# A change to a kernel

A Trainium2 kernel in raw Bass for eight cores. Each change is traced through the code before it is run; then its result is given, and at the end why.

## The reference

~~~python
import jax, jax.numpy as jnp
from jax import lax
import numpy as np
D_MODEL = 1024
BATCH = 8
SEQ = 8192
DEPTH = 1
EPS = 1e-6
D_FF = 2816
A_WIDTH = 1024
A_GROUPS = 8
A_GROUP_DIM = A_WIDTH // A_GROUPS
A_CHUNK = 128
B_HEADS = 4
B_KEY_DIM = D_MODEL // 2
B_VAL_DIM = D_MODEL
B_HEAD_K = B_KEY_DIM // B_HEADS
B_HEAD_V = B_VAL_DIM // B_HEADS
B_GATE_RANK = 16
B_GATE_TAU = 16.0
B_CHUNK = 64
IN_SIZES = (A_WIDTH, A_WIDTH,
            B_KEY_DIM, B_KEY_DIM,
            B_VAL_DIM, B_VAL_DIM,
            B_GATE_RANK,
            2 * D_MODEL)
D_IN = sum(IN_SIZES)
kernel_name = "hybrid_gmlp_gla_macaron_block"
def _rmsnorm(x, g):
    xf = x.astype(jnp.float32)
    y = xf * lax.rsqrt(jnp.mean(xf * xf, axis=-1, keepdims=True) + EPS)
    return (y * g.astype(jnp.float32)).astype(x.dtype)
def _layernorm(x, g, b):
    xf = x.astype(jnp.float32)
    mu = jnp.mean(xf, axis=-1, keepdims=True)
    var = jnp.mean(jnp.square(xf - mu), axis=-1, keepdims=True)
    y = (xf - mu) * lax.rsqrt(var + EPS)
    return (y * g.astype(jnp.float32) + b.astype(jnp.float32)).astype(x.dtype)
def _swiglu(x, w_in, w_out):
    a, b = jnp.split(x @ w_in, 2, axis=-1)
    return (jax.nn.silu(a) * b) @ w_out
def _split(z, sizes):
    idx = [int(i) for i in np.cumsum(sizes)[:-1]]
    return jnp.split(z, idx, axis=-1)
def _gmlp_mixer(u, v, ln_g, ln_b, w_s, b_s):
    bsz, s, _ = u.shape
    u = jax.nn.gelu(u, approximate=False)
    v = _layernorm(jax.nn.gelu(v, approximate=False), ln_g, ln_b)
    v = v.reshape(bsz, s // A_CHUNK, A_CHUNK, A_GROUPS, A_GROUP_DIM)
    mask = jnp.tril(jnp.ones((A_CHUNK, A_CHUNK), dtype=bool))
    ws = jnp.where(mask[None], w_s, jnp.zeros_like(w_s))
    sp = jnp.einsum('gij,bnjgc->bnigc', ws, v) + b_s.T[None, None, :, :, None]
    return u * sp.reshape(bsz, s, A_WIDTH)
def _gla_mixer(q, k, v, r, a_lr, w_alpha, b_alpha, head_g):
    bsz, s, _ = q.shape
    n = s // B_CHUNK
    f32 = jnp.float32
    log_a = jax.nn.log_sigmoid((a_lr @ w_alpha + b_alpha).astype(f32)) / B_GATE_TAU
    def heads(t, d):
        return t.astype(f32).reshape(bsz, n, B_CHUNK, B_HEADS, d).transpose(0, 3, 1, 2, 4)
    qh = heads(q, B_HEAD_K) * (B_HEAD_K ** -0.5)
    kh = heads(k, B_HEAD_K)
    vh = heads(v, B_HEAD_V)
    bcum = jnp.cumsum(heads(log_a, B_HEAD_K), axis=3)
    b_mid = bcum[:, :, :, B_CHUNK // 2 - 1:B_CHUNK // 2, :]
    b_last = bcum[:, :, :, -1, :]
    q_in = qh * jnp.exp(bcum - b_mid)
    k_in = kh * jnp.exp(b_mid - bcum)
    scores = jnp.einsum('bhnik,bhnjk->bhnij', q_in, k_in)
    cmask = jnp.tril(jnp.ones((B_CHUNK, B_CHUNK), dtype=bool))
    scores = jnp.where(cmask, scores, 0.0)
    o_intra = jnp.einsum('bhnij,bhnjv->bhniv', scores, vh)
    q_out = qh * jnp.exp(bcum)
    k_st = kh * jnp.exp(b_last[:, :, :, None, :] - bcum)
    decay = jnp.exp(b_last)
    def step(state, xs):
        qn, kn, vn, dn = xs
        o = jnp.einsum('bhik,bhkv->bhiv', qn, state)
        state = dn[..., None] * state + jnp.einsum('bhjk,bhjv->bhkv', kn, vn)
        return state, o
    s0 = jnp.zeros((bsz, B_HEADS, B_HEAD_K, B_HEAD_V), f32)
    xs = (jnp.moveaxis(q_out, 2, 0), jnp.moveaxis(k_st, 2, 0),
          jnp.moveaxis(vh, 2, 0), jnp.moveaxis(decay, 2, 0))
    _, o_inter = lax.scan(step, s0, xs)
    o = o_intra + jnp.moveaxis(o_inter, 0, 2)
    o = o.transpose(0, 2, 3, 1, 4).reshape(bsz, s, B_HEADS, B_HEAD_V)
    o = o * lax.rsqrt(jnp.mean(o * o, axis=-1, keepdims=True) + EPS) * head_g.astype(f32)
    o = o.reshape(bsz, s, B_VAL_DIM).astype(v.dtype)
    return o * jax.nn.silu(r)
def setup_inputs(seed: int = 0) -> dict:
    key = jax.random.key(seed)
    ks = iter(jax.random.split(key, 32))
    L = DEPTH
    def w(shape, fan_in):
        return jax.random.normal(next(ks), shape, jnp.float32) * fan_in ** -0.5
    def gain(shape):
        return 1.0 + 0.1 * jax.random.normal(next(ks), shape, jnp.float32)
    def small(shape, scale):
        return scale * jax.random.normal(next(ks), shape, jnp.float32)
    return {
        "x": jax.random.normal(next(ks), (BATCH, SEQ, D_MODEL), jnp.float32),
        "ffn1_norm": gain((L, D_MODEL)),
        "ffn1_w_in": w((L, D_MODEL, 2 * D_FF), D_MODEL),
        "ffn1_w_out": w((L, D_FF, D_MODEL), D_FF),
        "mix_norm": gain((L, D_MODEL)),
        "w_in": w((L, D_MODEL, D_IN), D_MODEL),
        "b_gate": small((L, 2 * D_MODEL), 0.1),
        "a_ln_gain": gain((L, A_WIDTH)),
        "a_ln_bias": small((L, A_WIDTH), 0.02),
        "a_w_s": w((L, A_GROUPS, A_CHUNK, A_CHUNK), A_CHUNK),
        "a_b_s": gain((L, A_GROUPS, A_CHUNK)),
        "b_w_alpha": w((L, B_GATE_RANK, B_KEY_DIM), B_GATE_RANK),
        "b_b_alpha": small((L, B_KEY_DIM), 0.5),
        "b_head_norm": gain((L, B_HEADS, B_HEAD_V)),
        "w_proj_a": w((L, A_WIDTH, D_MODEL), A_WIDTH),
        "w_proj_b": w((L, B_VAL_DIM, D_MODEL), B_VAL_DIM),
        "w_o": w((L, D_MODEL, D_MODEL), D_MODEL),
        "ffn2_norm": gain((L, D_MODEL)),
        "ffn2_w_in": w((L, D_MODEL, 2 * D_FF), D_MODEL),
        "ffn2_w_out": w((L, D_FF, D_MODEL), D_FF),
        "final_norm": gain((D_MODEL,)),
    }
def reference(x, ffn1_norm, ffn1_w_in, ffn1_w_out, mix_norm, w_in, b_gate,
              a_ln_gain, a_ln_bias, a_w_s, a_b_s, b_w_alpha, b_b_alpha, b_head_norm,
              w_proj_a, w_proj_b, w_o, ffn2_norm, ffn2_w_in, ffn2_w_out, final_norm):
    for l in range(DEPTH):
        x = x + 0.5 * _swiglu(_rmsnorm(x, ffn1_norm[l]), ffn1_w_in[l], ffn1_w_out[l])
        h = _rmsnorm(x, mix_norm[l])
        z = h @ w_in[l]
        u_a, v_a, q_b, k_b, v_b, r_b, alr_b, g = _split(z, IN_SIZES)
        gate_a, gate_b = jnp.split(jax.nn.sigmoid(g + b_gate[l]), 2, axis=-1)
        y_a = _gmlp_mixer(u_a, v_a, a_ln_gain[l], a_ln_bias[l], a_w_s[l], a_b_s[l]) @ w_proj_a[l]
        y_b = _gla_mixer(q_b, k_b, v_b, r_b, alr_b, b_w_alpha[l], b_b_alpha[l],
                         b_head_norm[l]) @ w_proj_b[l]
        x = x + (gate_a * y_a + gate_b * y_b) @ w_o[l]
        x = x + 0.5 * _swiglu(_rmsnorm(x, ffn2_norm[l]), ffn2_w_in[l], ffn2_w_out[l])
    return _rmsnorm(x, final_norm)
~~~

## The kernel

This version passes the check below. Parts that the changes do not touch are left out, as marked.

~~~python
import bisect
import numpy as np
from contextlib import ExitStack
import concourse.bass as bass
import concourse.mybir as mybir
from concourse.bass_utils import run_bass_kernel_spmd
F32 = mybir.dt.float32
BF16 = mybir.dt.bfloat16
AF = mybir.ActivationFunctionType
ALU = mybir.AluOpType
D = 1024
DFF = 2816
NF = DFF // 128
T = 512
# ... lines 15 to 25 left out
class PT:
    __slots__ = ("bank", "ops", "left")
    def __init__(self):
        self.bank = None
        self.ops = []
        self.left = 0
class Op:
    __slots__ = ("eng", "fn", "deps", "idx", "signal", "sigidx", "dma", "sem", "semval",
                 "cost", "lat", "tab", "dcost", "order", "start", "end", "alloc", "pts", "prio")
class Prog:
# ... lines 36 to 44 left out
    def add(self, eng, fn, reads=(), writes=(), dma_sem=None, cost=100, lat=0, tab=None, dcost=0,
            alloc=(), after=(), prio=None):
        i = len(self.ops)
        deps = set(after)
        for k in reads:
            w = self.lw.get(k)
            if w is not None:
                deps.add(w)
        for k in writes:
            w = self.lw.get(k)
            if w is not None:
                deps.add(w)
            r = self.rd.get(k)
            if r:
                deps.update(r)
        for k in writes:
            self.lw[k] = i
            self.rd[k] = []
        for k in reads:
            if k in self.rd:
                self.rd[k].append(i)
            else:
                self.rd[k] = [i]
        deps.discard(i)
        op = Op()
        op.eng, op.fn, op.deps, op.idx = eng, fn, deps, i
        op.signal, op.sigidx = False, -1
        op.dma = dma_sem is not None
        op.sem, op.semval = dma_sem, 0
        op.cost, op.lat, op.tab, op.dcost = cost, lat, tab, dcost
        op.order = -1
        op.start = op.end = 0
        op.alloc = list(alloc)
        op.pts = {k for k in list(reads) + list(writes) if isinstance(k, PT)}
        op.prio = i if prio is None else prio
        for p in op.pts:
            p.ops.append(i)
            p.left += 1
        self.ops.append(op)
        return i
# ... lines 85 to 253 left out
    def emit(self, nc, es):
# ... lines 255 to 257 left out
        for e in self.ENGS:
            n = self.sig_cnt[e] // EPOCH + 1
            eng_sems[e] = [es.enter_context(nc.semaphore(f"e_{e}_{k}")) for k in range(n)]
# ... lines 261 to 298 left out
        def _(e):
            run("pe", e)
        @block.scalar
        def _(e):
            run("act", e)
        @block.vector
        def _(e):
            run("dve", e)
        @block.gpsimd
        def _(e):
            run("pool", e)
        @block.sync
        def _(e):
# ... lines 312 to 317 left out
def build_nc(n_tok=SEQ):
    assert n_tok % T == 0
    n_pass = n_tok // T
    nc = bass.Bass("TRN2", target_bir_lowering=False, dynamic_dma_scratch_size=8192)
    P = Prog()
    es = ExitStack()
    def dram_in(name, shape):
        return nc.dram_tensor(name, list(shape), F32, kind="ExternalInput").ap()
# ... lines 326 to 339 left out
    y_d = nc.dram_tensor("y", [n_pass, 128, 8, T], F32, kind="ExternalOutput").ap()
    x2_d = nc.dram_tensor("s_x2", [128, 8, T], F32, kind="Internal").ap()
    w_scr = {k: nc.dram_tensor("s_" + k, list(v.shape[:-1]) + [v.shape[-1] + 64], BF16,
                               kind="Internal").ap()[:, :, 0:v.shape[-1]] for k, v in w_src.items()}
# ... lines 344 to 354 left out
    class Buf:
        def __init__(self, start, dt, chunk, shift=0):
            self.g, self.dt, self.n = at_g[start] + shift if isinstance(start, str) else start, dt, chunk
            self.size = chunk * (4 if dt is F32 else 2) // 1024
        def ap(self, c=0, k=1):
            if self.dt is F32:
                o = self.g * 256 + c * self.n
                return arena[:, o:o + k * self.n]
            o = self.g * 512 + c * self.n
            return arena_b[:, o:o + k * self.n]
        def key(self, c=0, k=1):
            a = self.g + c * self.size
            return [("A", i) for i in range(a, a + k * self.size)]
    X = [Buf("x0", F32, T), Buf("x1", F32, T), Buf("EE", F32, T)]
    H = [Buf("h0", BF16, T), Buf("h1", BF16, T), Buf("u", BF16, T, 44)]
# ... lines 370 to 379 left out
    EE = Buf("EE", F32, T)
# ... lines 381 to 386 left out
    RS = [Buf("rstd", F32, T), Buf("tabA", F32, T), Buf("tabA", F32, T, 2)]
# ... lines 388 to 392 left out
    RING = [Buf(at_g["ring"] + 8 * i, BF16, 4096) for i in range(NRING)]
# ... lines 394 to 397 left out
    ones_b = sb("ones_b", (128, 128), BF16)
    smask = sb("smask", (128, T), F32)
    cols = sb("cols", (128, 96), F32)
# ... lines 401 to 403 left out
    CN_F1, CN_MX, CN_F2, CN_FIN, CN_BG, CN_HG = 0, 8, 16, 24, 32, 48
# ... lines 405 to 415 left out
    def pa(p, a=0, z=512):
        return ps[p.bank][:, a:z]
# ... lines 418 to 424 left out
    state = {"at": 0, "wcnt": 0, "hold": ()}
    def next_at():
        state["at"] += 1
        return state["at"] % 4
    def pe(items, reads, writes, n=512, start=True, stop=True, alloc=(), after=()):
        items = [(o, list(pp)) for o, pp in items]
        k = sum(len(pp) for _, pp in items)
        def fn(e):
            ins = None
            for o, pp in items:
                m = len(pp)
                oa = o()
                for i, (l, r) in enumerate(pp):
                    ins = e.matmul(oa, l, r, start=start and i == 0, stop=stop and i == m - 1)
            return ins
        return P.add("pe", fn, reads, writes, cost=c_mm(n, k), lat=PE_LAT, alloc=alloc, after=after)
    def act(fn, reads, writes, n=512, k=1, tab=None, cost=None, after=()):
        return P.add("act", fn, reads, writes, cost=cost or c_act(n, k), lat=75, tab=tab, after=after)
    def dve(fn, reads, writes, n=512, k=1, fast=1):
        return P.add("dve", fn, reads, writes, cost=c_dve(n, k, fast), lat=90)
    def pool(fn, reads, writes, cost):
        return P.add("pool", fn, reads, writes, cost=cost, lat=60)
    DMA_PLAIN, DMA_CAST = 1 / 345.0, 1 / 280.0
    def dma(eng, out, in_, reads, writes, sem, nbytes, cast=False, after=()):
        return P.add(eng, lambda e: e.dma_start(out=out, in_=in_), reads, writes, dma_sem=sem,
                     cost=550 if eng == "pool" else 60, dcost=nbytes * (DMA_CAST if cast else DMA_PLAIN),
                     after=after)
    bg = []
    def step(n=1):
        for _ in range(min(n, len(bg))):
            bg.pop(0)()
    def flush():
        step(len(bg))
    seen = set()
    def next_slot():
# ... lines 460 to 466 stand in the diff
        buf, q = (RING[slot], f"{slot}") if dst is None else (dst, f"e{dst.g}")
        d = buf.ap()[:, 0:n]
# ... lines 469 to 479 stand in the diff
        for g in range(4):
            loads.append(dma("sp", WST.ap(g), w_src[kind][j][:, g * 1024:(g + 1) * 1024], [], WST.key(g),
                             f"wst{g}", 524288))
# ... lines 483 to 488 stand in the diff
            after=after)
    def convert(name, after):
        i = MW[name]
        seen.add(("mw", i))
        dma("pool", w_scr["mw"][i], w_src["mw"][i], [], [("scr", "mw", i)], f"cv{i}", 2097152, cast=True, after=after)
    def convert_p(j, after):
        i = MW[f"p{j}"]
        seen.add(("mw", i))
        src, scr = w_src["mw"][i], w_scr["mw"][i]
        pst = Buf("EE", F32, 2048, 8 * (j % 2))
        half = Buf("at", BF16, 2048, 4 * (j % 2))
        dma("pool", scr[:, 0:2048], src[:, 0:2048], [], [("scr", "mw", i, 0)], f"pc{j}", 1048576, cast=True,
            after=after)
        dma("sp", pst.ap(), src[:, 2048:4096], [], pst.key(), f"ps{j % 2}", 1048576, after=after if j < 2 else ())
        for kc in range(8):
            act(lambda e, kc=kc: e.activation(
                out=half.ap()[:, kc * 256:(kc + 1) * 256], in_=pst.ap()[:, kc * 256:(kc + 1) * 256],
                func=AF.Copy, scale=cols[:, CN_HG + kc:CN_HG + kc + 1]),
                pst.key() + [("cols",)], half.key(), n=256)
        dma("sp", scr[:, 2048:4096], half.ap(), half.key(), [("scr", "mw", i)], f"pw{j % 2}", 524288)
    def stream_p(j):
        i = MW[f"p{j}"]
        slot = next_slot()
        seen.add(("mw", i))
        src = w_src["mw"][i]
        half = Buf(RING[slot].g, BF16, 2048)
        pst = Buf("B", F32, 2048, 8 * (j % 2))
        dma("pool", half.ap(0), src[:, 0:2048], [], half.key(0), f"pc{slot}", 1048576, cast=True,
            after=state["hold"])
        dma("sp", pst.ap(), src[:, 2048:4096], [], pst.key(), f"ps{j % 2}", 1048576, after=state["hold"])
        def scale(e):
# ... lines 520 to 534 left out
        slot = stream("mw", MW[name], after=state["hold"] if new and name != "g0" else ())
# ... lines 536 to 545 left out
    def setup():
# ... lines 547 to 576 left out
        v(lambda e: e.tensor_scalar(out=bgh, in0=cols[:, CN_BG:CN_BG + 16], scalar1=0.5,
                                    scalar2=None, op0=ALU.mult), [("cols",)], [("bgh",)], n=16)
        v(lambda e: e.tensor_scalar(out=nba, in0=cols[:, CN_BA:CN_BA + 4], scalar1=-1.0,
                                    scalar2=None, op0=ALU.mult), [("cols",)], [("nba",)], n=16)
# ... lines 581 to 583 left out
        def wsm32(e):
            ins = None
            for g in range(8):
                ins = e.tensor_tensor(out=wm[:, g * 128:(g + 1) * 128], in0=wst_st[:, g * 128:(g + 1) * 128],
                                      in1=u_st, op=ALU.mult)
            return ins
        v(wsm32, k_ws + k_u, k_wm, n=2000)
        pp = [PT(), PT()]
        for part in range(3):
# ... lines 593 to 595 left out
            for half in range(2):
                pe([(lambda p=pp[half]: pa(p), [(ones_b[:], hi[:, half * 512:(half + 1) * 512])])],
                   [("ones",)] + k_hi, [pp[half]], start=part == 0, stop=part == 2,
                   alloc=[pp[half]] if part == 0 else ())
        def tabf(e):
            ins = None
            for g in range(8):
                ins = e.scalar_tensor_tensor(
                    out=TABA.ap()[:, g * 128:(g + 1) * 128], in0=pa(pp[g // 4], (g % 4) * 128, (g % 4 + 1) * 128),
                    scalar=cols[:, CN_LB + g:CN_LB + g + 1], in1=bs_st[:, g * 128:(g + 1) * 128],
                    op0=ALU.mult, op1=ALU.add)
            return ins
        v(tabf, pp + [("cols",)] + k_bs, TABA.key(), n=2000)
    def setup_state():
# ... lines 610 to 620 stand in the diff
    def rstd_of(p, r):
        act(lambda e: e.activation(out=RS[r].ap(), in_=pa(p), func=AF.Ln, bias=eps_c, scale=1.0 / D),
            [p, ("cols",)], RS[r].key(), tab=TAB_EXP)
        act(lambda e: e.activation(out=RS[r].ap(), in_=RS[r].ap(), func=AF.Exp, scale=-0.5),
            RS[r].key(), RS[r].key(), tab=TAB_EXP)
    def norm_head(r=0, ns=0, quick=False):
        if not quick:
            acc = NSETS[ns][1]
            dve(lambda e: e.tensor_reduce(out=nrm[:, 0:16], in_=acc.ap().rearrange("p (b t) -> p b t", t=32),
                                          axis=mybir.AxisListType.X, op=ALU.add, apply_transpose=True),
                acc.key(), [("nrm", 0)])
            def gather(e):
                ins = None
                for q in range(1, 4):
                    ins = e.tensor_copy(out=nrm[0:32, 16 * q:16 * q + 16], in_=nrm[32 * q:32 * q + 32, 0:16])
                return ins
            dve(gather, [("nrm", 0)], [("nrm", 1)], n=30, k=3)
            dve(lambda e: e.tensor_reduce(out=nrm[0:32, 64:80],
                                          in_=nrm[0:32, 0:64].rearrange("p (q b) -> p b q", q=4),
                                          axis=mybir.AxisListType.X, op=ALU.add),
                [("nrm", 0), ("nrm", 1)], [("nrm", 2)], n=64)
            sm = nrm[0:32, 64:80]
            pool(lambda e: e.tensor_scalar(out=sm, in0=sm, scalar1=1.0 / D, scalar2=EPS, op0=ALU.mult, op1=ALU.add),
                 [("nrm", 2)], [("nrm", 2)], 240)
            pool(lambda e: e.tensor_tensor(out=sm, in0=sm, in1=neg16[0:32, :], op=ALU.pow),
                 [("nrm", 2), ("negh",)], [("nrm", 2)], 3000)
            def spread(e):
                ins = None
                for q in range(1, 4):
                    ins = e.tensor_copy(out=nrm[32 * q:32 * q + 32, 64:80], in_=sm)
                return ins
            dve(spread, [("nrm", 2)], [("nrm", 3)], n=30, k=3)
            dve(lambda e: e.transpose(out=RS[r].ap(), in_=nrm[:, 64:80].unsqueeze(2).to_broadcast([128, 16, 32])),
                [("nrm", 2), ("nrm", 3)], RS[r].key())
            return
        p = PT()
        pe([(lambda: pa(p), [(ones_b[:], SQB.ap())])], [("ones",)] + SQB.key(), [p], alloc=[p])
        rstd_of(p, r)
    def norm_finish(b, cn, hb=None, r=0, ns=0, quick=False):
        def one(c):
            src = X[b].ap(c)
            dst, key = (src, X[b].key(c)) if hb is None else (H[hb].ap(c), H[hb].key(c))
            dve(lambda e: e.scalar_tensor_tensor(
                out=dst, in0=src, scalar=cols[:, cn + c:cn + c + 1], in1=RS[r].ap(), op0=ALU.mult, op1=ALU.mult),
                X[b].key(c) + RS[r].key() + [("cols",)], key, n=560)
        return [lambda: norm_head(r, ns, quick)] + [lambda c=c: one(c) for c in range(8)]
    def raw_in(b, cn, hb, c, eng):
        g = cols[:, cn + c:cn + c + 1]
        if eng == "act":
            act(lambda e: e.activation(out=H[hb].ap(c), in_=X[b].ap(c), func=AF.Copy, scale=g),
                X[b].key(c) + [("cols",)], H[hb].key(c), n=560)
        else:
# ... lines 673 to 689 stand in the diff
            kk = [k for x in keys[a:z] for k in x]
            last = pe([(lambda a=a, z=z: pa(p), pairs[a:z])], wkeys + kk, [p], start=a == 0, stop=z == len(pairs),
                      alloc=[p] if a == 0 else ())
        return last
    def HK(hb):
        return [H[hb].key(c) for c in range(8)]
    def ffn_evict(ba, bb, B, c, r):
        i = next_at()
        if r is None:
            act(lambda e: e.activation(out=AT.ap(i), in_=pa(ba), func=AF.Silu), [ba], AT.key(i), tab=TAB_SILU)
            dve(lambda e: e.tensor_tensor(out=B.ap(c), in0=pa(bb), in1=AT.ap(i), op=ALU.mult),
# ... lines 701 to 703 left out
        dve(lambda e: e.tensor_tensor(out=AT.ap(i), in0=pa(ba), in1=RS[r].ap(), op=ALU.mult),
            [ba] + RS[r].key(), AT.key(i))
        act(lambda e: e.activation(out=AT.ap(i), in_=AT.ap(i), func=AF.Silu), AT.key(i), AT.key(i), tab=TAB_SILU)
        dve(lambda e: e.tensor_tensor(out=AT.ap(i2), in0=pa(bb), in1=RS[r].ap(), op=ALU.mult),
            [bb] + RS[r].key(), AT.key(i2))
        dve(lambda e: e.tensor_tensor(out=B.ap(c), in0=AT.ap(i), in1=AT.ap(i2), op=ALU.mult),
            AT.key(i) + AT.key(i2), B.key(c))
    def ffn_in(hb, slot, j, B, r=None):
        W = RING[slot].ap().rearrange("p (g k n) -> p g k n", g=4, k=8)
        wk = Buf(RING[slot].g, BF16, 1024)
        last = None
        for jj in range(2):
            tiles = []
            for g in (2 * jj, 2 * jj + 1):
                p = PT()
                last = dense(p, [(W[:, g, kc, :], H[hb].ap(kc)) for kc in range(8)], wk.key(g), HK(hb))
                tiles.append(p)
# ... lines 721 to 723 left out
    def ffn_in_wide(hb, slot, j, B, r=None):
# ... lines 725 to 736 left out
    def ffn_row(slot, m, B, cut=True):
        W = slot.ap()[:, 0:NF * 128].rearrange("p (k n) -> p k n", k=NF)
        p = PT()
# ... lines 740 to 742 left out
    def ffn_out(b, slot, m, B, ns=0, quick=False):
        p, last = ffn_row(RING[slot], m, B, ns == 0)
        dve(lambda e: e.scalar_tensor_tensor(
            out=X[b].ap(m), in0=pa(p), scalar=0.5, in1=X[b].ap(m), op0=ALU.mult, op1=ALU.add),
            [p] + X[b].key(m), X[b].key(m))
        norm_sq(b, m, ns, quick)
        return last
    def ffn_out2(slot, m, B):
        i = m % 4
        dma("sp", XR.ap(i), x_d[2, :, m, :], [], XR.key(i), f"xr{i}", 262144)
        p, last = ffn_row(RING[slot], m, B, False)
        dve(lambda e: e.scalar_tensor_tensor(
            out=XR.ap(i), in0=pa(p), scalar=0.5, in1=XR.ap(i), op0=ALU.mult, op1=ALU.add),
            [p] + XR.key(i), XR.key(i))
        dma("sp", x2_d[:, m, :], XR.ap(i), XR.key(i), [("x2s", m)], f"xs{i}", 262144)
        return last
    def ffn(b, hb, kin, kout, hooks=None):
        hooks = hooks or {}
        for j in range(11):
            ffn_in(hb, stream(kin, j), j, BB[0])
        flush()
        for m in range(8):
            ffn_out(b, stream(kout, m), m, BB[0])
            if m in hooks:
                hooks[m]()
    def ffn_last(b, hb):
        for j in range(11):
            (ffn_in_wide if j == 0 else ffn_in)(hb, stream("f2i", j), j, BB[0], 0)
        sl = [RING[stream("f2o", m)] if m < 5 else stream("f2o", m, dst=Buf("u", BF16, 4096, 8 * (m - 5)))
# ... lines 772 to 777 stand in the diff
                cuts = [0, 14, 18, 20, 21, NF] if a == 0 and m == 0 else [0, 18, NF] if a == 0 and m == 1 else [0, NF]
                for k0, k1 in zip(cuts[:-1], cuts[1:]):
                    pe([(lambda p=p: pa(p, 0, n), [(W[:, kc, :], BB[0].ap(kc)[:, a:z]) for kc in range(k0, k1)])],
                       sl[m].key() + [k for c in range(k0, k1) for k in BB[0].key(c)], [p], n=n,
                       start=k0 == 0, stop=k1 == NF, alloc=[p] if k0 == 0 else ())
                xs = X[b].ap(m)[:, a:z]
                kx = [("xp", m, a)]
                dve(lambda e, p=p, xs=xs: e.scalar_tensor_tensor(
                    out=xs, in0=pa(p, 0, n), scalar=0.5, in1=xs, op0=ALU.mult, op1=ALU.add),
                    [p] + X[b].key(m), kx, n=n)
                o = ACC if m == 0 else SQ
                oi = o.ap(0 if m == 0 else m % 4)[:, 0:n]
                ko = o.key(0 if m == 0 else m % 4)
# ... lines 791 to 796 stand in the diff
            pe([(lambda: pa(ph, 0, n), [(ones_b[:], SQB.ap()[:, 0:n])])], [("ones",)] + SQB.key(), [ph], n=n,
               alloc=[ph])
            rs = RS[0].ap()[:, 0:n]
            act(lambda e: e.activation(out=rs, in_=pa(ph, 0, n), func=AF.Ln, bias=eps_c, scale=1.0 / D),
# ... lines 801 to 815 stand in the diff
        p = PT()
        def fn(e):
            ins = None
            for kc in range(8):
                j = kc % 4
                ins = e.matmul(ps[p.bank][32 * j:32 * j + 32, :], walr[:, kc, :], H[hb].ap(kc),
                               start=kc < 4, stop=kc >= 4, tile_position=(0, 32 * j))
            return ins
        P.add("pe", fn, [("walr",)] + [k for x in HK(hb) for k in x], [p], cost=640, lat=PE_LAT, alloc=[p])
        i = next_at()
        t = AT.ap(i)[0:32, :]
        dve(lambda e: e.tensor_copy(out=t, in_=pa(p)[0:32, :]), [p], AT.key(i))
        for q in range(1, 4):
            o, ko = (t, AT.key(i)) if q < 3 else (ALR.ap()[0:32, :], [("alr", 0)] + ALR.key())
            dve(lambda e, q=q, o=o: e.tensor_tensor(out=o, in0=pa(p)[32 * q:32 * q + 32, :], in1=t, op=ALU.add),
                [p] + AT.key(i), ko)
        def spread(e):
            ins = None
            for q in range(1, 4):
                ins = e.tensor_copy(out=ALR.ap()[32 * q:32 * q + 32, :], in_=ALR.ap()[0:32, :])
            return ins
        dve(spread, [("alr", 0)], ALR.key(), n=256, k=3)
        decay_ps[:] = [PT() for _ in range(4)]
        pp = list(decay_ps)
        def heads(e):
            ins = None
            for h in range(4):
                r = slice(32 * h, 32 * h + 32)
                ins = e.matmul(pa(pp[h]), wal4[r, h * 128:(h + 1) * 128], ALR.ap()[r, :], start=True, stop=True,
                               tile_position=(32 * h, 0))
            return ins
        return lambda: P.add("pe", heads, ALR.key() + [("wal4",)], pp, cost=430, lat=PE_LAT, alloc=pp)
    decay_ps = []
    def decay_head(h, par):
        p = decay_ps[h]
        i = next_at()
        act(lambda e: e.activation(out=AT.ap(i), in_=pa(p), func=AF.Exp, scale=-1.0, bias=nba[:, h:h + 1]),
            [p, ("nba",)], AT.key(i), n=620, tab=TAB_EXP)
        act(lambda e: e.activation(out=AT.ap(i), in_=AT.ap(i), func=AF.Ln, bias=one_c),
            AT.key(i) + [("cols",)], AT.key(i), n=620, tab=TAB_EXP)
        E1, E2 = EE.ap(2 * h), EE.ap(2 * h + 1)
        dve(lambda e: e.tensor_tensor_scan(out=E2, data0=smask[:], data1=AT.ap(i), initial=0.0,
                                           op0=ALU.mult, op1=ALU.add),
            [("smask",)] + AT.key(i), EE.key(2 * h + 1), n=1080)
        act(lambda e: e.activation(out=E1, in_=E2, func=AF.Exp, scale=-1.0 / 16.0),
            EE.key(2 * h + 1), EE.key(2 * h), tab=TAB_EXP)
        act(lambda e: e.activation(out=E2, in_=E2, func=AF.Exp, scale=1.0 / 16.0),
            EE.key(2 * h + 1), EE.key(2 * h + 1), tab=TAB_EXP)
        dve(lambda e: e.tensor_copy(out=dcols[par][:, 4 * h:4 * h + 4],
                                    in_=E1.rearrange("p (s n) -> p s n", s=4)[:, :, 127]),
            EE.key(2 * h), [("dcol", par, h)], n=64)
# ... lines 867 to 872 left out
    def feat(slot, W, lo, hb):
        p = PT()
        dense(p, [(W[:, kc, lo:lo + 128], H[hb].ap(kc)) for kc in range(8)], RING[slot].key(), HK(hb))
        return p
    def tok(slot, W, s, hb):
        p = PT()
        dense(p, [(H[hb].ap(kc)[:, s * 128:(s + 1) * 128], W[:, kc, :]) for kc in range(8)],
              RING[slot].key(), HK(hb))
        return p
    def mix_k(hb):
        slot, W = mws("k")
        for h in range(4):
            p = feat(slot, W, h * 128, hb)
# ... lines 886 to 892 stand in the diff
    def mix_q(hb):
        slot, W = mws("q")
        for h in range(4):
            p = feat(slot, W, h * 128, hb)
            dve(lambda e, h=h, p=p: e.scalar_tensor_tensor(
                out=MT.ap(h), in0=pa(p), scalar=QSCALE, in1=EE.ap(2 * h), op0=ALU.mult, op1=ALU.mult),
                [p] + EE.key(2 * h), MT.key(h))
            step(1)
    def scores(s):
        tk = slice(s * 128, (s + 1) * 128)
        p = PT()
        pe([(lambda h=h: pa(p, h * 128, (h + 1) * 128), [(MT.ap(4 + h)[:, tk], MT.ap(h)[:, tk])]) for h in range(4)],
           MK + MQ, [p], n=128, alloc=[p])
        dve(lambda e: e.tensor_tensor(out=SC.ap(s), in0=pa(p),
                                      in1=mask4[:].rearrange("p h n -> p (h n)"), op=ALU.mult),
            [p, ("mask4",)], SC.key(s))
    def state_step(s, par):
# ... lines 910 to 912 left out
        for hp in range(2):
            p = PT()
            pe([(lambda h=h, p=p: pa(p, (h % 2) * 256, (h % 2) * 256 + 256),
                 [(KTv[:, h, s, :], V.ap(2 * s + h // 2)[:, (h % 2) * 256:(h % 2) * 256 + 256])])
                for h in (2 * hp, 2 * hp + 1)], KT.key(hp) + V.key(2 * s + hp), [p], n=256, alloc=[p])
            def up(e, hp=hp, p=p):
                ins = None
                for h in (2 * hp, 2 * hp + 1):
                    a = (h % 2) * 256
                    ins = e.scalar_tensor_tensor(out=R.ap(hp)[:, a:a + 256], in0=R.ap(hp)[:, a:a + 256],
                                                 scalar=dp[:, 4 * h + sp_:4 * h + sp_ + 1],
                                                 in1=pa(p, a, a + 256), op0=ALU.mult, op1=ALU.add)
# ... lines 925 to 961 left out
    def layer_norm(s):
        bn, mvv, _ = st(s)
# ... lines 964 to 993 left out
    def out_chunk(s):
        tk = slice(s * 128, (s + 1) * 128)
        _, _, ss = st(s)
# ... lines 997 to 1051 left out
    def mix_gate(hb, hooks=()):
        for j in range(4):
# ... lines 1054 to 1057 left out
            for jj in range(2):
# ... lines 1059 to 1072 left out
                dve(lambda e, i1=i1, b4=b4, tb=tb: e.scalar_tensor_tensor(
                    out=TMP.ap(tb), in0=AT.ap(i1), scalar=1.0, in1=pa(b4), op0=ALU.add, op1=ALU.mult),
# ... lines 1075 to 1077 left out
                dve(lambda e, i2=i2, b3=b3: e.scalar_tensor_tensor(
                    out=AT.ap(i2), in0=AT.ap(i2), scalar=1.0, in1=pa(b3), op0=ALU.add, op1=ALU.mult),
                    AT.key(i2) + [b3], AT.key(i2))
                dve(lambda e, i2=i2, tb=tb, m=m: e.tensor_tensor(
                    out=MT.ap(m), in0=TMP.ap(tb), in1=AT.ap(i2), op=ALU.add),
                    AT.key(i2) + TMP.key(tb), MT.key(m))
                step(1)
    def mix_out(b, hooks=(), raw=None):
        for g in range(2):
            slot, W = mws(f"wo{g}")
            for mi in range(4):
                m = 4 * g + mi
                p = PT()
                dense(p, [(W[:, kc, mi * 128:(mi + 1) * 128], MT.ap(kc)) for kc in range(8)],
                      RING[slot].key(), [MT.key(c) for c in range(8)], (6, 7) if m < 2 else None)
                dve(lambda e, m=m, p=p: e.scalar_tensor_tensor(
                    out=X[b].ap(m), in0=pa(p), scalar=0.5, in1=X[b].ap(m), op0=ALU.mult, op1=ALU.add),
                    [p] + X[b].key(m), X[b].key(m))
                norm_sq(b, m)
                if raw is not None:
                    raw_in(b, CN_F2, raw, m, "act")
                step(1)
                if m in hooks:
                    hooks[m]()
    later = []
    def decay_hooks(hb, par):
        return {1: lambda: later.append(decay_alr(hb)), 2: lambda: (later.pop()(), decay_head(0, par)), 3: lambda: decay_head(1, par),
# ... lines 1105 to 1138 stand in the diff
        for b, j in order:
# ... lines 1140 to 1148 stand in the diff
        setup()
        slot = {}
        for t in range(11):
            for b, m in ((2, t - 3), (0, t), (1, t - 1)):
                if not 0 <= m < 8:
                    continue
                if m not in slot:
                    slot[m] = stream("f1o", m)
# ... lines 1157 to 1160 left out
                if b == 0 and m in (1, 4):
                    convert(names.pop(0), [e])
                if b == 0 and m < 2:
                    convert_p(m, [e])
                if (b, m) == (0, 7):
                    for f in norm_finish(0, CN_MX, 0, 0, 0, True):
                        f()
                    decay_alr(0)()
                    for h in range(4):
                        decay_head(h, 0)
                if (b, m) == (1, 7):
                    bg.extend([lambda: None] * 8 + norm_finish(1, CN_MX, 1, 0, 2))
        setup_state()
    def shared_f2(fin):
        load_x(2, 2, x2_d)
        slot = {}
        for b, j in [(0, 0), (0, 1), (1, 0), (1, 1)] + [(b, j) for j in range(2, 11) for b in range(2)]:
            if j not in slot:
                slot[j] = stream("f2i", j)
            if (b, j) == (1, 0):
                flush()
            if (b, j) == (0, 4):
                bg.extend([(lambda c=c: norm_sq(2, c)) for c in range(8)])
            if (b, j) == (1, 10):
                bg.extend(norm_finish(2, CN_MX, 0))
            ffn_in(b, slot[j], j, BB[b])
        slot = {}
        hooks = decay_hooks(0, 0)
        for t in range(9):
            for b, m in ((0, t), (1, t - 1)):
                if not 0 <= m < 8:
                    continue
                if m not in slot:
                    slot[m] = stream("f2o", m)
                ffn_out(b, slot[m], m, BB[b], 1 + b)
                step(4)
                if (b, m) == (0, 7):
                    f = final(0, 1)
                    f[0]()
                    fin.extend(f[1:])
            if t in hooks:
                flush()
                hooks[t]()
# ... lines 1204 to 1210 stand in the diff
    for p in range(n_pass):
        b = p % 2
        last = p + 1 == n_pass
        h1 = (p + 1) % 2 if p > 1 else None
        hm = p % 2
        h2 = hm
        bg.extend(fin)
        mix_k(hm)
        mix_q(hm)
        if p != 0 and p != 2:
            flush()
        mix_vb(hm, b)
        flush()
        if p == 2:
            load_x(2, 0, x2_d)
        if p > 1 and not last:
            load_x(p + 1)
        mix_va(hm)
        mix_r(hm, b)
        mix_u(hm)
        if p > 1 and not last:
# ... lines 1232 to 1239 stand in the diff
        flush()
        fin = []
        if p == 0:
            fin = [lambda: None] * 4 + norm_finish(0, CN_F2, 0)
            continue
        if last:
            norm_head()
            ffn_last(b, h2)
            break
        bg.extend(norm_finish(b, CN_F2, h2))
# ... lines 1250 to 1253 left out
        ffn(1 - b, h1, "f1i", "f1o")
        hm = h1
        bg.extend(norm_finish(1 - b, CN_MX, hm))
        ffn(b, h2, "f2i", "f2o", decay_hooks(hm, 1 - b))
        fin = final(p)
    P.emit(nc, es)
    es.close()
    return nc
def _colmat(v):
    v = np.asarray(v, np.float32).reshape(-1, 128)
    return v.T
# ... lines 1265 to 1268 left out
def make_in_maps(inputs, n_tok=SEQ, n_cores=8):
    f = lambda k: np.ascontiguousarray(np.asarray(inputs[k], np.float32))
    n_pass = n_tok // T
    ar = np.arange
    cols = np.zeros((128, 96), np.float32)
# ... lines 1274 to 1329 left out
def unpack(ys, n_tok=SEQ):
# ... lines 1331 to 1340 left out
~~~

## The check

Each version is built for the chip and then run in the instruction-level simulator with its race detector on. The run must end, and the outputs must be finite and agree with the reference within bounds. A version can fail by a data race, a semaphore race, a deadlock, NaN or inf, wrong values, a read of memory that it has not written, or a refusal by the build. The simulator fills memory that was never written with NaN and refuses most reads of bytes that still belong to an earlier tile.

## Change 1, to the kernel above

~~~diff
--- before.py
+++ after.py
@@ -460,7 +460,7 @@
         slot = state["wcnt"] % NRING
         state["wcnt"] += 1
         return slot
-    def stream(kind, j, after=(), dst=None):
+    def stream(kind, j, after=(), dst=None, store=True):
         src, scr = w_src[kind][j], w_scr[kind][j]
         n = src.shape[-1]
         slot = next_slot() if dst is None else None
@@ -469,11 +469,12 @@
         if (kind, j) not in seen:
             seen.add((kind, j))
             dma("pool", d, src, [], buf.key(), f"wc{q}", 128 * n * 4, cast=True, after=after)
-            dma("sp", scr, d, buf.key(), [("scr", kind, j)], f"ws{q}", 128 * n * 2)
+            if store:
+                dma("sp", scr, d, buf.key(), [("scr", kind, j)], f"ws{q}", 128 * n * 2)
         else:
             dma("sp", d, scr, [("scr", kind, j), ("scr", kind, j, 0)], buf.key(), f"w{q}", 128 * n * 2, after=after)
         return slot if dst is None else dst
-    def stream_staged(kind, j):
+    def stream_staged(kind, j, hook=None):
         slot = next_slot()
         loads = []
         seen.add((kind, j))
@@ -483,6 +484,8 @@
             kk = Buf(RING[slot].g, BF16, 1024).key(g)
             act(lambda e, g=g: e.copy(out=RING[slot].ap()[:, g * 1024:(g + 1) * 1024], in_=WST.ap(g)),
                 WST.key(g), kk, n=1024)
+            if g == 1 and hook:
+                hook()
         return slot, loads
     def store_w(slot, kind, j, after=()):
         dma("sp", w_scr[kind][j], RING[slot].ap(), RING[slot].key(), [("scr", kind, j)], f"ws{slot}", 1048576,
@@ -610,11 +613,11 @@
         v(lambda e: e.memset(R.ap(0, 2), 0.0), [], R.key(0, 2), n=1024)
         v(lambda e: e.memset(SBF.ap(0), 0.0), [], SBF.key(0), n=1024)
     NSETS = [([0, 1, 2, 3], ACC), ([0, 1], ACC), ([2], Buf("sq", F32, T, 6))]
-    def norm_sq(b, c, ns=0, quick=False):
+    def norm_sq(b, c, ns=0, quick=False, after=()):
         tiles, acc = NSETS[ns]
         i = tiles[c % len(tiles)]
         sq, ksq = (acc.ap(), acc.key()) if c == 0 else (SQ.ap(i), SQ.key(i))
-        act(lambda e: e.activation(out=sq, in_=X[b].ap(c), func=AF.Square), X[b].key(c), ksq)
+        act(lambda e: e.activation(out=sq, in_=X[b].ap(c), func=AF.Square), X[b].key(c), ksq, after=after)
         if c > 0:
             o, ko = (SQB.ap(), SQB.key()) if c == 7 and quick else (acc.ap(), acc.key())
             dve(lambda e: e.tensor_tensor(out=o, in0=acc.ap(), in1=sq, op=ALU.add), acc.key() + ksq, ko)
@@ -673,17 +676,17 @@
             dve(lambda e: e.tensor_scalar(out=H[hb].ap(c), in0=X[b].ap(c), scalar1=g, scalar2=1.0,
                                           op0=ALU.mult, op1=ALU.mult),
                 X[b].key(c) + [("cols",)], H[hb].key(c))
-    def load_x(p, b=None, src=None, after=()):
+    def load_x(p, b=None, src=None, after=(), cc=range(8)):
         b = p % 2 if b is None else b
         last = None
-        for c in range(8):
+        for c in cc:
             s_ = x_d[p, :, c, :] if src is None else src[:, c, :]
             last = dma("sp", X[b].ap(c), s_, [] if src is None else [("x2s", c)], X[b].key(c), f"x{b}{c}",
                        128 * T * 4, after=after)
         return last
-    def store_y(p, c):
+    def store_y(p, c, after=()):
         b = p % 2
-        dma("sp", y_d[p, :, c, :], X[b].ap(c), X[b].key(c), [("y", b, c)], f"y{b}{c}", 128 * T * 4)
+        dma("sp", y_d[p, :, c, :], X[b].ap(c), X[b].key(c), [("y", b, c)], f"y{b}{c}", 128 * T * 4, after=after)
     def dense(p, pairs, wkeys, keys, cuts=None):
         cuts = [0] + list(cuts or []) + [len(pairs)]
         for a, z in zip(cuts[:-1], cuts[1:]):
@@ -772,6 +775,7 @@
               for m in range(8)]
         def piece(a, z):
             n = z - a
+            fold = []
             for m in range(8):
                 W = sl[m].ap()[:, 0:NF * 128].rearrange("p (k n) -> p k n", k=NF)
                 p = PT()
@@ -791,6 +795,16 @@
                 act(lambda e, xs=xs, oi=oi: e.activation(out=oi, in_=xs, func=AF.Square), kx, ko, n=n)
                 if m > 0:
                     t, kt_ = (SQB.ap()[:, 0:n], SQB.key()) if m == 7 else (ACC.ap()[:, 0:n], ACC.key())
+                gm = cols[:, CN_FIN + m:CN_FIN + m + 1]
+                if m < 7:
+                    fold.append(lambda xs=xs, gm=gm, kx=kx: dve(
+                        lambda e: e.tensor_scalar(out=xs, in0=xs, scalar1=gm, scalar2=1.0, op0=ALU.mult, op1=ALU.mult),
+                        kx + [("cols",)], kx, n=n))
+                    if m > 1:
+                        fold.pop(0)()
+                else:
+                    act(lambda e, xs=xs, gm=gm: e.activation(out=xs, in_=xs, func=AF.Copy, scale=gm),
+                        kx + [("cols",)], kx, n=n)
                     dve(lambda e, t=t, oi=oi: e.tensor_tensor(out=t, in0=ACC.ap()[:, 0:n], in1=oi, op=ALU.add),
                         ACC.key() + ko, kt_, n=n)
             ph = PT()
@@ -801,15 +815,14 @@
                 [ph, ("cols",)], RS[0].key(), tab=TAB_EXP, n=n)
             act(lambda e: e.activation(out=rs, in_=rs, func=AF.Exp, scale=-0.5), RS[0].key(), RS[0].key(),
                 tab=TAB_EXP, n=n)
-            for m in range(8):
-                xs = X[b].ap(m)[:, a:z]
-                dve(lambda e, m=m, xs=xs: e.scalar_tensor_tensor(
-                    out=xs, in0=xs, scalar=cols[:, CN_FIN + m:CN_FIN + m + 1], in1=rs, op0=ALU.mult, op1=ALU.mult),
-                    RS[0].key() + [("cols",), ("xp", m, a)], [("xp", m, a)], n=n)
-                if m % 4 == 3:
-                    ys = X[b].ap(m - 3, 4).rearrange("p (c n) -> p c n", c=4)[:, :, a:z]
-                    dma("sp", y_d[n_pass - 1, :, m - 3:m + 1, a:z], ys, [("xp", i, a) for i in range(m - 3, m + 1)],
-                        [("yp", m, a)], f"yl{m}{a}", 512 * n * 4)
+            for f in fold:
+                f()
+            for m in (0, 4):
+                ys = X[b].ap(m, 4).rearrange("p (c n) -> p c n", c=4)[:, :, a:z]
+                ky = [("xp", i, a) for i in range(m, m + 4)]
+                dve(lambda e, ys=ys: e.tensor_tensor(out=ys, in0=ys, in1=rs.unsqueeze(1).to_broadcast([128, 4, n]),
+                                                     op=ALU.mult), RS[0].key() + ky, ky, n=4 * n)
+                dma("sp", y_d[n_pass - 1, :, m:m + 4, a:z], ys, ky, [("yp", m, a)], f"yl{m}{a}", 512 * n * 4)
         for a, z in ((0, 256), (256, 384), (384, 512)):
             piece(a, z)
     def decay_alr(hb):
@@ -886,7 +899,7 @@
             dve(lambda e, h=h, p=p: e.tensor_tensor(out=MT.ap(4 + h), in0=pa(p), in1=EE.ap(2 * h + 1), op=ALU.mult),
                 [p] + EE.key(2 * h + 1), MT.key(4 + h))
             if h % 2 == 1:
-                P.add("sp", lambda e, h=h: e.dma_start_transpose(
+                state["tk"] = P.add("sp", lambda e, h=h: e.dma_start_transpose(
                     out=KTv[:, h - 1:h + 1, :, :].rearrange("p h s n -> p (h s) n"), in_=MT.ap(3 + h, 2)),
                     MT.key(3 + h, 2), KT.key(h // 2), dma_sem=f"tk{h // 2}", cost=100, dcost=2000)
             step(1)
@@ -1105,34 +1118,30 @@
                 4: lambda: decay_head(2, par), 5: lambda: decay_head(3, par)}
     def shared_f1():
         setup0()
-        slot = {0: stream_staged("f1i", 0)[0]}
+        warm = PT()
+        pe([(lambda: pa(warm, 0, 128), [(ones_b[:], ones_b[:])]) for _ in range(48)], [("ones",)], [warm], n=256,
+           alloc=[warm])
+        slot = {0: stream_staged("f1i", 0, lambda: load_x(0, cc=range(4)))[0]}
         lx = [0, 0, 0]
-        lx[0] = load_x(0)
-        def first(b, s):
-            p = PT()
+        lx[0] = load_x(0, cc=range(4, 8))
+        def first(b):
             for c in range(8):
                 raw_in(b, CN_F1, b, c, "dve")
-                sqc = Buf("sq", BF16, T).ap(c % 4)
-                kq = Buf("sq", BF16, T).key(c % 4)
-                act(lambda e, c=c, sqc=sqc: e.activation(out=sqc, in_=X[b].ap(c), func=AF.Square), X[b].key(c), kq)
-                pe([(lambda p=p: pa(p), [(ones_b[:], sqc)])], [("ones",)] + kq, [p], start=c == 0, stop=c == 7,
-                   alloc=[p] if c == 0 else ())
-            rstd_of(p, b)
-        first(0, 0)
+                norm_sq(b, c, 0, True)
+            norm_head(b, 0, True)
+        first(0)
         e0 = ffn_in_wide(0, slot[0], 0, BB[0], 0)
         lx[1] = load_x(1)
-        first(1, 0)
+        first(1)
         slot[1], loads = stream_staged("f1i", 1)
         e1 = ffn_in_wide(1, slot[0], 0, BB[1], 1)
-        slot[2] = stream("f1i", 2, after=[loads[2]])
+        slot[2] = stream("f1i", 2, after=[loads[1]], store=False)
         cast2 = P.lw[RING[slot[2]].key()[0]]
-        slot[3] = stream("f1i", 3, after=[loads[3]])
+        slot[3] = stream("f1i", 3, after=[loads[3]], store=False)
+        slot[4] = stream("f1i", 4, after=[cast2], store=False)
         lx[2] = load_x(2, 2, after=[cast2])
         ffn_in(0, slot[1], 1, BB[0], 0)
         e1 = ffn_in(1, slot[1], 1, BB[1], 1)
-        for c in range(8):
-            norm_sq(2, c, 0, True)
-        bg.extend(norm_finish(2, CN_F1, 2, 2, 0, True))
         order = [(b, j) for j in (2, 3, 4) for b in (0, 1)] + [(2, j) for j in range(5)] + [
             (b, j) for j in range(5, 11) for b in range(3)]
         names = ["k", "q", "vb0", "vb1", "va0", "va1", "r0", "r1", "u0", "u1"]
@@ -1140,9 +1149,12 @@
             if (b, j) == (2, 0):
                 flush()
             if j not in slot:
-                slot[j] = stream("f1i", j, after=[lx[2]] if j == 4 else ())
+                slot[j] = stream("f1i", j)
             e = ffn_in(b, slot[j], j, BB[b], b if b < 2 else None)
-            if b == 2 and j < 2:
+            if b == 1 and j == 2:
+                bg.extend([(lambda c=c, e=e: [norm_sq(2, i, 0, after=[e]) for i in (c, c + 1)]) for c in (0, 2, 4, 6)])
+                bg.extend(norm_finish(2, CN_F1, 2, 2))
+            if (b, j) in ((2, 0), (2, 1), (1, 2), (1, 3), (1, 4)):
                 store_w(slot[j], "f1i", j, after=[e])
             if b == 0 and j >= 3:
                 convert(names.pop(0), [e])
@@ -1204,7 +1216,7 @@
         fin.extend(final(1, 2))
     def final(p, ns=0):
         f = norm_finish(p % 2, CN_FIN, None, 0, ns)
-        return [f[0]] + [(lambda c=c: (f[1 + c](), store_y(p, c))) for c in range(8)]
+        return [f[0]] + [(lambda c=c: (f[1 + c](), store_y(p, c, [state["tk"]] if p < 2 else ()))) for c in range(8)]
     assert n_pass >= 3
     shared_f1()
     fin = []
@@ -1232,8 +1244,9 @@
             bg.extend([(lambda c=c, b=b: (norm_sq(1 - b, c), norm_sq(1 - b, c + 1))) for c in range(0, 8, 2)])
             bg.extend([lambda: None] + norm_finish(1 - b, CN_F1, h1))
         if p == 0:
-            mix_gate(hm, {3: lambda: (decay_alr(1)(), decay_head(0, 1))})
-            mix_out(b, {0: lambda: decay_head(1, 1), 1: lambda: decay_head(2, 1), 2: lambda: decay_head(3, 1)})
+            mix_gate(hm, {3: lambda: later.append(decay_alr(1))})
+            mix_out(b, {0: lambda: (later.pop()(), decay_head(0, 1)), 1: lambda: decay_head(1, 1),
+                        2: lambda: decay_head(2, 1), 3: lambda: decay_head(3, 1)})
         else:
             mix_gate(hm)
             mix_out(b, raw=h2 if last else None)
~~~

### Trace

**Step 1. Hunks in order.**
- `stream`: new `store` flag; skips the write of `w_scr[kind][j]` on semaphore `ws{slot}`.
- `stream_staged`: `hook` called after the g == 1 copy.
- `norm_sq`: passes `after` to its Square.
- `load_x`, `store_y`: chunk range `cc`, and `after`.
- `piece` in `ffn_last`, first part: list `fold`, gain `gm` multiplied into `xs`, an ACT Copy for m == 7, placed between the `t, kt_` line and the accumulation.
- `piece`, second part: eight `scalar_tensor_tensor` calls become two broadcast `tensor_tensor` calls with two stores.
- `mix_k`: saves the transpose's op index in `state["tk"]`.
- `shared_f1`: `warm` matmuls, split X load, `first` on ACC/SQB, slots 2 to 4 with `store=False`, norm of batch 2 through `bg` and without `quick`, `store_w` for more slots.
- `final`: stores of p < 2 wait on `state["tk"]`.
- p == 0: decay hooks moved from `mix_gate` to `mix_out`.

**Step 2. Scratch written for f1i 2, 3, 4?**
Later passes call `ffn(1 - b, h1, "f1i", "f1o")`; with `(kind, j)` in `seen` they read `scr`. With `store=False` the writer must be elsewhere. The test `(b, j) in ((2, 0), (2, 1), (1, 2), (1, 3), (1, 4))` covers j = 0 and 1 at batch 2 and j = 2, 3, 4 at batch 1. `store_w` reads `RING[slot].key()` and writes `("scr", kind, j)`, the key that the reload reads. Batch 2 still reads those slots later, which is read against read. The next overwrite of a slot is a writer on the same keys and gets the store as a dependency. All five are stored.

**Step 3. Does slot 4 collide with slot 0?**
Stream 4 is now issued before the loop. The old loop also held slots 0 to 4 together: stream 4 came at (0, 4) and (2, 0) followed, reading slot 0. So `NRING` is at least 5 in a version that passes, and the order of slot numbers is unchanged. `cast2` is an op index already added. No collision.

**Step 4. The warm-up.**
48 items each run `matmul` of `ones_b` by `ones_b` into columns 0 to 127 of one bank with start true. Operands are 128 by 128 BF16, keyed `("ones",)`. All writes are on TensorE, and the Trainium skill's PSUM page says that matmuls start and complete in program order, so the overwrites are ordered. Nothing reads the bank; it has one op in `PT.ops`. Harmless.

**Step 5. `first` through `norm_sq`.**
c = 0: Square writes ACC. c = 1: Square writes SQ tile 1, then ACC += it. c = 7: the sum goes to SQB because `quick` is true. `norm_head(b, 0, True)` multiplies ones by SQB into p, then `rstd_of(p, b)` writes RS[b]. For batch 1, ACC is overwritten at c = 0 behind the readers of batch 0 by `ACC.key()`. Eight squares are summed. The two halves of `load_x(0)` cover c 0 to 3 and 4 to 7, both added before `first(0)`.

**Step 6. Batch 2's norm without `quick`.**
The bg items make `norm_sq(2, i, 0, after=[e])` for pairs (0,1) to (6,7), then `norm_finish(2, CN_F1, 2, 2)`. Flush at (2, 0) ensures that H[2] is traced before its first reader. This path reads `neg16` under `("negh",)`, and it now runs before `setup()`; formerly every norm this early was quick. Who writes `neg16`? Setup lines 547 to 576 and `setup0` are left out, so whether the write precedes this read is not shown. The question stays open and carries no verdict.

**Step 7. `piece`, the `fold` list.**
Run m: m = 0 appends f0; m = 1 appends f1; m = 2 appends f2 and runs f0; m = 6 appends f6 and runs f4. After the loop f5 and f6 remain, and `for f in fold: f()` runs them. m = 7 gets its gain from the ACT Copy. Each multiply writes `kx`, whose earlier reader is the Square, so the square sees the value before the gain. Each chunk gets its gain once.

**Step 8. `piece`, the sum of squares.**
What happens to the line after the new block? The old text was
`if m > 0:` / `t, kt_ = ...` / `dve(lambda e, t=t, oi=oi: e.tensor_tensor(out=t, in0=ACC..., in1=oi, op=ALU.add), ...)`,
both inner lines at the same indentation. The new lines sit between them, ending in `else:` and the ACT Copy. The `dve(...)` line keeps its indentation, equal to that of the body of `else:`. It therefore now belongs to the `else` of `if m < 7:`.

Run it:
- m = 0: Square to ACC; `fold.append`. No add (as before).
- m = 1: Square to SQ tile 1; `t` is set to ACC; the `m < 7` branch runs; no add.
- m = 4: Square to SQ tile 0; no add.
- m = 6: Square to SQ tile 2; no add.
- m = 7: Square to SQ tile 3; `t` is SQB; the add runs: SQB = ACC + sq7.

So SQB holds x0² + x7². The squares of chunks 1 to 6 are never read. Names are bound, keys are ordered, and nothing hangs or reads unwritten bytes.

**Step 9. Effect.**
`pe([(lambda: pa(ph, 0, n), [(ones_b[:], SQB...)])]` sums 256 of the 1024 channels, and Ln still uses `scale=1.0 / D` with D = 1024. The mean square is about a quarter of the true one, so `rs` is about twice too large. Every output of `y_d[n_pass - 1]`, 512 tokens per core in the three pieces (0,256), (256,384), (384,512), comes out about double. Finite, and far outside any bound.

**Step 10. The broadcast multiply.**
`ys` is [128, 4, n] over chunks m to m+3; `rs.unsqueeze(1).to_broadcast([128, 4, n])` has the same shape, both F32 in SBUF on VectorE. The keys `("xp", i, a)` for four chunks cover what was written, and the DMA reads the same keys. Semaphore names `yl{m}{a}` use m = 0, 4 with three a values: distinct.

**Step 11. `state["tk"]` and the decay hooks.**
`final` is called with p < 2 from `shared_f2`, which runs within the loop, where the printed order puts `mix_k` of pass 0 ahead of any pass's `final`; the lambda reads the index late, so it names an op already added. In p == 0, `later.append(decay_alr(1))` at hook 3 of `mix_gate` precedes `later.pop()()` at m = 0 of `mix_out`; heads 0 to 3 follow at m = 0 to 3. `decay_ps` is filled before `decay_head` reads it. The hook call in `mix_gate` is in lines left out.

**Step 12. Forecast.**
The lost accumulation in step 8 is certain on every schedule: the last pass is normalised by two chunks out of eight. The `neg16` question in step 6 would show earlier as an unwritten read, but the deciding lines are not printed and it is only possible. The version is expected to run to the end and give wrong values in the last 512 tokens per core.

Verdict before the run: it gives wrong values (chance of passing: 3 in 100).

### Result

The version gave wrong values.

~~~text
output 0 (8, 8192, 1024): relative error 2.518e-01 (under 2e-2 is asked for); farthest at (6, 8087, 750): 10.65417766571045 for 4.885780334472656
~~~

## Trying a fix

Steps 8 and 9 found this. The 10.654 for 4.886 at token 8087, 407 tokens into the last pass, is a factor of 2.18, near the forecast doubling. A relative error of about 1 on one pass of 16 gives about 0.25 overall, as the 2.518e-01 reported.

~~~diff
--- before.py
+++ after.py
@@ -796,4 +796,6 @@
                 if m > 0:
                     t, kt_ = (SQB.ap()[:, 0:n], SQB.key()) if m == 7 else (ACC.ap()[:, 0:n], ACC.key())
+                    dve(lambda e, t=t, oi=oi: e.tensor_tensor(out=t, in0=ACC.ap()[:, 0:n], in1=oi, op=ALU.add),
+                        ACC.key() + ko, kt_, n=n)
                 gm = cols[:, CN_FIN + m:CN_FIN + m + 1]
                 if m < 7:
@@ -806,6 +808,4 @@
                     act(lambda e, xs=xs, gm=gm: e.activation(out=xs, in_=xs, func=AF.Copy, scale=gm),
                         kx + [("cols",)], kx, n=n)
-                    dve(lambda e, t=t, oi=oi: e.tensor_tensor(out=t, in0=ACC.ap()[:, 0:n], in1=oi, op=ALU.add),
-                        ACC.key() + ko, kt_, n=n)
             ph = PT()
             pe([(lambda: pa(ph, 0, n), [(ones_b[:], SQB.ap()[:, 0:n])])], [("ones",)] + SQB.key(), [ph], n=n,
~~~

The add runs again for m = 1 to 7, so SQB holds all eight squares and Ln's division by D fits. The fold, the ACT gain for m == 7 and the broadcast multiply stay. The add's keys order it after each Square and before the reuse of its SQ tile. The six extra adds per piece shift the schedule a little, yet bring no new buffer or semaphore. An error near 0.25 leaves little room for a second fault elsewhere. Chance of passing: 95 in 100.

The patched version passed the check.

The run confirms that adding all eight squares brings the output within bounds, in the simulator; the patched version was not run on a chip. The patch cures the fault: it moves one `dve` call back under `if m > 0:`, adds no dependency beyond those of the calls it restores, and gives up nothing of the change. The printed lines show no other place with this slip.

## Why change 1 failed

The deciding rule is Python's block structure, in the code: a line belongs to the nearest open block at its indentation, whatever block it was written for. Before the change the `t, kt_` line and the add stood together under `if m > 0:`, so every trip after the first accumulated. Key tracking cannot notice a missing add, since the ops left are ordered correctly. A chip would compute the same wrong numbers (not run).

The trace in hindsight. The forecast was right. Step 8 decided it, and step 9's factor of two and last 512 tokens agree with the message.

Step 6 rested on left-out lines: whoever writes `neg16` before batch 2's norm is not printed. The patched version keeps that norm and passes, so in the simulator the read is covered. Step 11 left the hook call in `mix_gate` unseen; the patched version keeps the moved hooks too, and its pass speaks for them.

To carry over. When a diff inserts a block, such as an if/else, in front of context lines, reread those unchanged lines at their indentation to see which block they now belong to. Inside a loop, run the first, middle and last trips to see on which they still execute.
